# A change to a kernel

A Trainium2 kernel in raw Bass. Each change is traced through the code before it is run; then its result is given, and at the end why.

## The inputs

From the reference program:

~~~python
D_MODEL = 1024
BATCH = 1
SEQ = 512
DEPTH = 2
N_MEM = 256
N_MIXERS = 2
N_GLA = (DEPTH + 1) // 2
N_CONV = DEPTH // 2
GLA_HEADS = 4
GLA_DK = 128
GLA_DV = 256
GLA_QK = GLA_HEADS * GLA_DK
GLA_V = GLA_HEADS * GLA_DV
GLA_GATE_RANK = 16
GLA_GATE_NORM = 16.0
GLA_CHUNK = 64
CONV_CH = D_MODEL
CONV_WIDTH = 31
MEM_HEADS = 4
MEM_DH = 128
MEM_W = MEM_HEADS * MEM_DH
D_FF = 2816
ALPHA = (2 * DEPTH) ** 0.25
BETA = (8 * DEPTH) ** -0.25
LN_EPS = 1e-5
RMS_EPS = 1e-6
GLA_IN = 2 * GLA_QK + 2 * GLA_V + GLA_GATE_RANK + MEM_W
GLA_OUT_IN = GLA_V + MEM_W
CONV_IN = 2 * CONV_CH + MEM_W
CONV_OUT_IN = CONV_CH + MEM_W
kernel_name = "hybrid_gla_conformer_deepnorm_memory"
_drawn_inputs = setup_inputs
def setup_inputs(seed: int = 0) -> dict:
    key = jax.random.key(seed)
    ks = jax.random.split(key, 20)
    nrm = lambda k, shape, s: jax.random.normal(k, shape, jnp.float32) * s
    return {
        "x": nrm(ks[0], (BATCH, SEQ, D_MODEL), 1.0),
        "mem": nrm(ks[1], (BATCH, N_MEM, D_MODEL), 1.0),
        "ln_g": 1.0 + nrm(ks[2], (DEPTH, 3, D_MODEL), 0.01),
        "ln_b": nrm(ks[3], (DEPTH, 3, D_MODEL), 0.01),
        "ffn1_w_gu": nrm(ks[4], (DEPTH, D_MODEL, 2 * D_FF), D_MODEL ** -0.5),
        "ffn1_w_down": nrm(ks[5], (DEPTH, D_FF, D_MODEL), BETA * D_FF ** -0.5),
        "ffn2_w_gu": nrm(ks[6], (DEPTH, D_MODEL, 2 * D_FF), D_MODEL ** -0.5),
        "ffn2_w_down": nrm(ks[7], (DEPTH, D_FF, D_MODEL), BETA * D_FF ** -0.5),
        "mem_w_kv": nrm(ks[8], (DEPTH, D_MODEL, 2 * MEM_W), D_MODEL ** -0.5),
        "gla_w_in": nrm(ks[9], (N_GLA, D_MODEL, GLA_IN), D_MODEL ** -0.5),
        "gla_w_gate2": nrm(ks[10], (N_GLA, GLA_GATE_RANK, GLA_QK), GLA_GATE_RANK ** -0.5),
        "gla_b_gate": nrm(ks[11], (N_GLA, GLA_QK), 0.01),
        "gla_g_onorm": 1.0 + nrm(ks[12], (N_GLA, GLA_DV), 0.01),
        "gla_w_out": nrm(ks[13], (N_GLA, GLA_OUT_IN, D_MODEL), BETA * GLA_OUT_IN ** -0.5),
        "conv_w_in": nrm(ks[14], (N_CONV, D_MODEL, CONV_IN), D_MODEL ** -0.5),
        "conv_w_dw": nrm(ks[15], (N_CONV, CONV_WIDTH, CONV_CH), CONV_WIDTH ** -0.5),
        "conv_b_dw": nrm(ks[16], (N_CONV, CONV_CH), 0.01),
        "conv_ln_g": 1.0 + nrm(ks[17], (N_CONV, CONV_CH), 0.01),
        "conv_ln_b": nrm(ks[18], (N_CONV, CONV_CH), 0.01),
        "conv_w_out": nrm(ks[19], (N_CONV, CONV_OUT_IN, D_MODEL), BETA * CONV_OUT_IN ** -0.5),
    }
def setup_inputs(seed=0):
    import zlib
    import numpy as np
    out = dict(_drawn_inputs(seed))
    spreads = {}
    factors = {'gla_w_gate2': 3.108,
     'gla_b_gate': 24.252,
     'gla_g_onorm': 55.629,
     'conv_b_dw': 8.0,
     'conv_ln_g': 53.668,
     'conv_ln_b': 54.165,
     'mem': 3.328,
     'mem_w_kv': 3.24}
    for name, (base, spread) in spreads.items():
        noise = np.random.default_rng([zlib.crc32(name.encode()), seed]).standard_normal(out[name].shape)
        drawn = base * np.exp(spread * noise) if base else spread * noise
        out[name] = __import__('jax').numpy.asarray(drawn.astype(out[name].dtype))
    for name, factor in factors.items():
        out[name] = (out[name] * factor).astype(out[name].dtype)
    return out
~~~

## The kernel

This version passes the check below. Parts that the changes do not touch are left out, as marked.

~~~python
from contextlib import ExitStack
import concourse.bass as bass
from concourse import mybir
ALU = mybir.AluOpType
ACT = mybir.ActivationFunctionType
F32 = mybir.dt.float32
F32R = mybir.dt.float32r
I32 = mybir.dt.int32
AX_X = mybir.AxisListType.X
P = 128
SEQ = 512
D = 1024
DK = D // P
TB = SEQ // P
NMEM = 256
MB = NMEM // P
FF = 2816
FK = FF // P
HEADS = 4
DKH = 128
CHUNK = 64
NCH = SEQ // CHUNK
RANK = 16
WIDTH = 31
PAD = WIDTH - 1
DEPTH = 2
ALPHA = (2 * DEPTH) ** 0.25
LN_EPS = 1e-5
RMS_EPS = 1e-6
GATE_NORM = 16.0
MEM_SCALE = P ** -0.5
GLA_SCALE = DKH ** -0.5
OUT_K = 12
ALIGN = 112
ROW_G, ROW_B = 0, DEPTH * 3 * DK
ROW_BDW = 2 * ROW_B
ROW_CG, ROW_CB = ROW_BDW + DK, ROW_BDW + 2 * DK
ROW_GATE = ROW_BDW + 3 * DK
ROW_ONORM = ROW_GATE + HEADS
ROWS = ROW_ONORM + 2
KV_N = 0
N_FFN = FK + 16
FFN_N = [8, 70, 108, 168]
GLA_N, GLA_OUT_N = 46, 62
CONV_N, CONV_OUT_N = 146, 160
DIAG_N = CONV_N + 10
N_CHUNKS = 206
DOWN_K = [4, 4, 7, 7]
A_K, B_K = 4, 8
PE_C = 6
EARLY = 9
CONV_BLOCK = [0, 1, 2, 3, None, None, 6, 7, 4, 5]
TAP_BLOCK = [0, 2, 4]
GLU_BLOCK = [0, 1, 2, 3, 6, 7, 4, 5]
# ... lines 55 to 61 stand in the diff
SUMMED = FK - 2 * PLAIN
KEPT = 6
UP_BANKS = [(2, 3), (6, 7)]
LN_FFN = [0, 2, 3, 6]
LN_GLA_OUT, LN_CONV, LN_CONV_OUT = 1, 4, 5
LN_ROW = {0: 0, 1: 1, 2: 2, 3: 3, 5: 4, 6: 5}
HALVED = [6, 4, 6, 6, DK, 4, 6]
UNIT = [0, 2, 4, 6, 8, 9, 11]
HALF = SEQ // 2
def before(counts):
    return [sum(counts[:i]) for i in range(len(counts))]
Y_BASE = before(HALVED)
ACC_BASE = before([d - 1 for d in HALVED])
HALF_BASE = before([2 * (DK - d) for d in HALVED])
EVEN_BASE = before([6, 8, 6, 6, 0, 8, 6])
DOWN_BANKS = [(0, 1), (6, 7), (2, 3), ((0, 1), (6, 4))]
OUT_BANKS = [(0, 1), (2, 3), ((0, 1, 2, 3), (0, 1, 2, 3))]
FIN_BANK = [7, 6, 4, 7]
ROW_BANK = [(2, 3), (0, 1)]
LAST_ROWS = [(0, 0, 0, 4), (0, 1, 0, 4), (1, 0, 0, 4), (1, 1, 0, 2), (1, 1, 2, 2)]
def half_no(ln, h, d):
    return HALF_BASE[ln] + (DK - HALVED[ln]) * h + d - HALVED[ln]
def half_even(ln, h, d):
    first = HALVED[ln]
    return EVEN_BASE[ln] + first // 2 + (DK - first) * h + (d - first) // (1 + h) + 1
def x_base(ln, h=1):
    return DK * (UNIT[ln] + h + 1)
def tokens(ln, h):
    return slice(0, SEQ) if HALVED[ln] == DK else slice(HALF * h, HALF * h + HALF)
def blocks(ln, h):
    return range(TB) if HALVED[ln] == DK else range(2 * h, 2 * h + 2)
RES_BASE = [0, 16, 32, 48, 64, 64, 80]
RES_PER = 2
def gated_by(f, i):
    return PER_FFN * f + (2 * i if isinstance(i, int) and i < PLAIN else 4 * i - 2 * PLAIN)
def summed(f, i, g):
    return SUMMED * f - 2 * PLAIN + 2 * i + g
def build(nc, a, out):
    kv_dram = nc.dram_tensor("kv_scratch", (DEPTH, P, 2048), F32, kind="Internal").ap()
    diag_dram = nc.dram_tensor("diag_scratch", (len(TAPS_K), 2, P, 8, 2 * P), F32, kind="Internal").ap()
    lo_dram = nc.dram_tensor("lo_scratch", (EARLY, P, 8, 256), F32, kind="Internal").ap()
    with ExitStack() as ctx:
        def sem(name):
            return ctx.enter_context(nc.semaphore(name))
        def views(*specs):
            got = []
            with ExitStack() as part:
                for n, (name, shape, dt) in enumerate(specs):
                    got.append(part.enter_context(nc.sbuf_tensor(name, shape, dt)))
            return got
        def sb(name, shape, dt=F32):
            return ctx.enter_context(nc.sbuf_tensor(name, shape, dt))
        w_tap_hi = sb("w_tap_hi", [P, 2 * WIDTH], F32R)
        w_tap_lo = sb("w_tap_lo", [P, 2 * WIDTH], F32R)
        tiny = sb("tiny", [P, 72])
        prm = sb("prm", [P, ROWS])
        w_dw = sb("w_dw", [P, DK * WIDTH])
        ident = sb("ident", [P, P])
        ones = sb("ones", [P, P])
        small = sb("small", [P, 16])
        exp_last = sb("exp_last", [P, HEADS, NCH])
        align = sb("align", [P, ALIGN])
        xhi = sb("xhi", [P, DK, SEQ], F32R)
# ... lines 125 to 131 left out
        diag_tmp, = views(("diag_tmp", [P, 8, 2 * P], F32R))
# ... lines 133 to 202 left out
            sem(n) for n in ("rows_loaded", "first_loaded", "consts", "gate_w_loaded"))
        x_loaded = [sem("x_loaded0"), sem("x_loaded1")]
        mem_loaded = [sem("mem_loaded0"), sem("mem_loaded1")]
        raw_loaded = [sem("raw_loaded0"), sem("raw_loaded1")]
        hi_ready, lo_ready, w_used = sem("hi_ready"), sem("lo_ready"), sem("w_used")
        tr_done, tr_evac = sem("tr_done"), sem("tr_evac")
        mem_hi_ready, mem_ready = sem("mem_hi_ready"), sem("mem_ready")
        kv_evac, kv_stored, kv_loaded, first_hi, first_lo = (
            sem(n) for n in ("kv_evac", "kv_stored", "kv_loaded", "first_hi", "first_lo"))
        silu_done, mul_done, h_hi_done, h_done = (
            sem(n) for n in ("silu_done", "mul_done", "h_hi_done", "h_done"))
        y_even, y_evac, res_done, u0_ready, u_acc, q_acc, sq_done = (
            sem(n) for n in ("y_even", "y_evac", "res_done", "u0_ready", "u_acc", "q_acc", "sq_done"))
        shift_mm, shift_ready, stats_mm, stat_step, var_ready, rs_ready, rstd_diag, mean_mm, rstd_mm = (
            sem(n) for n in ("shift_mm", "shift_ready", "stats_mm", "stat_step", "var_ready",
                             "rs_ready", "rstd_diag", "mean_mm", "rstd_mm"))
        y_half, u_half, sq_half, q_half = (sem(n) for n in ("y_half", "u_half", "sq_half", "q_half"))
        centred, normed, affine_done, x_hi_ready, x_ready = (
            sem(n) for n in ("centred", "normed", "affine_done", "x_hi_ready", "x_ready"))
        gla_evac, z_mm, gate_act, gate_in, gate_chain, exps, prods = (
            sem(n) for n in ("gla_evac", "z_mm", "gate_act", "gate_in", "gate_chain",
                             "exps", "prods"))
        scores_mm, max_done, neg_max_done, p_exp, inv_done, p_norm, pt_mm, pt_evac, mo_mm, mo_hi_done, mo_done = (
            sem(n) for n in ("scores_mm", "max_done", "neg_max_done", "p_exp", "inv_done", "p_norm",
                             "pt_mm", "pt_evac", "mo_mm", "mo_hi_done", "mo_done"))
        kdt_mm, kdt_evac, att_mm, att_evac, ds_mm, state_done, o_mm, o_read, ss_done = (
            sem(n) for n in ("kdt_mm", "kdt_evac", "att_mm", "att_evac", "ds_mm", "state_done",
                             "o_mm", "o_read", "ss_done"))
        reset_done, att_clear, tap_init = sem("reset_done"), sem("att_clear"), sem("tap_init")
        rms_mm, rms_var, rms_rs, rms_diag, rms_bcast, y_scaled, y_ready, y_hi_done, y_done, gla_masks = (
            sem(n) for n in ("rms_mm", "rms_var", "rms_rs", "rms_diag", "rms_bcast", "y_scaled",
                             "y_ready", "y_hi_done", "y_done", "gla_masks"))
        diag_built, diag_stored = sem("diag_built"), sem("diag_stored")
        diag_loaded = [sem("diag_loaded0"), sem("diag_loaded1")]
        early_loaded, early_hi_done, early_done, early_stored = (
            sem(n) for n in ("early_loaded", "early_hi_done", "early_done", "early_stored"))
        conv_lo_loaded = [sem("conv_lo_loaded0"), sem("conv_lo_loaded1")]
        w_sum, ex_hi_ready, ex_lo_ready, part_mm, part_done, t_sum, t_hi_ready, t_ready = (
            sem(n) for n in ("w_sum", "ex_hi_ready", "ex_lo_ready", "part_mm", "part_done", "t_sum", "t_hi_ready", "t_ready"))
        conv_evac, glu_done, taps_done, conv_pad, tap_split, cin_hi_done, cin_done = (
            sem(n) for n in ("conv_evac", "glu_done", "taps_done", "conv_pad", "tap_split",
                             "cin_hi_done", "cin_done"))
        fin_mm, fin_act, fin_dve, out_stored = (sem(n) for n in ("fin_mm", "fin_act", "fin_dve", "out_stored"))
        gain_loaded, fin_rows, rows_centred, b_hi_done = (
            sem(n) for n in ("gain_loaded", "fin_rows", "rows_centred", "b_hi_done"))
        second_loaded, second_hi, second_lo = (sem(n) for n in ("second_loaded", "second_hi", "second_lo"))
        third_hi, third_lo, fin_pool = sem("third_hi"), sem("third_lo"), sem("fin_pool")
        block = ctx.enter_context(nc.Block())
        @block.sync
        def _(sp):
            def load(n, s, src, free=None):
                if not isinstance(n, int) or n >= 2:
                    if free is None:
                        sp.wait_ge(lo_ready, n - 1)
                    else:
                        sp.wait_ge(hi_ready, free)
                sp.dma_start(raw[:, s, 0:src.shape[1], 0:src.shape[2]], src).then_inc(raw_loaded[s], 16)
            def cols(w, c0, width=256):
                return w[:, :, bass.ds(c0, width)]
            def ffn(f):
                layer, which = divmod(f, 2)
                w_gu = a["ffn1_w_gu" if which == 0 else "ffn2_w_gu"][layer].rearrange("(k p) n -> p k n", p=P)
                w_dn = a["ffn1_w_down" if which == 0 else "ffn2_w_down"][layer].rearrange("(k p) n -> p k n", p=P)
                n0 = FFN_N[f]
                def diagonal_store(d):
                    sp.wait_ge(diag_built, d + 1)
                    sp.dma_start(diag_dram[d // 2, d % 2], diag_tmp[:, :, :].bitcast(F32)).then_inc(diag_stored, 16)
                if f == 0:
                    for i in range(FK // 2):
                        load(n0 + 2 * i, 0, cols(w_gu, i * 256))
                        if i in (1, 2):
                            diagonal_store(2 * i - 2)
# ... lines 275 to 282 stand in the diff
                        load(n0 + 2 * i + 1, 1, cols(w_gu, i * 256 + FF))
                    def early_load(e):
                        sp.dma_start(early_raw[:, :, :], cols(w_conv[:, 4 * (f - 1):4 * f, :], e * 256 + 256)).then_inc(early_loaded, 16)
                    def early_store(e):
                        to = lo_dram[bass.ds(e, 1), :, 4 * (f - 1):4 * f, :].rearrange("e p k n -> p (e k) n")
# ... lines 288 to 296 stand in the diff
                            gate_and_up(i)
                            sp.wait_ge(early_done, EARLY * (f - 1) + i - 1)
                            early_store(i - 3)
                            early_load(i - 2)
                    else:
                        with sp.Fori(0, FK // 2) as i:
                            gate_and_up(i)
                n0 += FK
                def down_loads(p, cs):
                    for c in cs:
                        k, kc = sum(DOWN_K[:c]), DOWN_K[c]
                        load(n0 + 4 * p + c, c % 2, cols(w_dn[:, k:k + kc, :], p * 256))
                down_loads(0, (0, 1))
                if f in (1, 2):
# ... lines 311 to 320 stand in the diff
                kc = TAPS_K[g]
                sp.wait_ge(w_used, DIAG_N + g - 1)
                for half, to in enumerate((whi, wlo)):
                    sp.dma_start(to[:, g % 2, 0:kc, :].bitcast(F32), diag_dram[g, half, :, 0:kc, :]).then_inc(diag_loaded[g % 2], 16)
            def out_proj(w, n0, free=None):
                w = w.rearrange("(k p) n -> p k n", p=P)
                wa, wb = w[:, B_K:B_K + A_K, :], w[:, 0:B_K, :]
                load(n0, 0, cols(wa, 0), free)
                load(n0 + 1, 1, cols(wa, 256), free)
                if free is not None:
                    diagonals(2)
                    diagonals(3)
                load(n0 + 2, 0, cols(wb, 0))
                load(n0 + 3, 1, cols(wb, 256))
                load(n0 + 4, 0, cols(wa, 512))
                load(n0 + 5, 1, cols(wa, 768))
                load(n0 + 6, 0, cols(wb, 512))
                load(n0 + 7, 1, cols(wb, 768))
            def load_parameters():
                r0 = 0
                for name, rows in (("ln_g", DEPTH * 3 * DK), ("ln_b", DEPTH * 3 * DK), ("conv_b_dw", DK),
                                   ("conv_ln_g", DK), ("conv_ln_b", DK), ("gla_b_gate", HEADS), ("gla_g_onorm", 2)):
                    src = a[name]
                    src = (src.rearrange("l w (k p) -> (l w k) p", p=P) if len(src.shape) == 3
                           else src.rearrange("l (k p) -> (l k) p", p=P))
                    sp.dma_start(rows_in[r0:r0 + rows, :], src).then_inc(rows_loaded, 16)
                    r0 += rows
                sp.dma_start(dw_in[:, :], a["conv_w_dw"][0]).then_inc(rows_loaded, 16)
            mem = a["mem"][0].rearrange("(b p) d -> p b d", p=P)
            w0 = a["mem_w_kv"][0].rearrange("(k p) n -> p k n", p=P)
            for i in range(2):
                half = slice(4 * i, 4 * i + 4)
                sp.dma_start(mem_in[:, :, i * 512:(i + 1) * 512], mem[:, :, i * 512:(i + 1) * 512]).then_inc(mem_loaded[i], 16)
                sp.dma_start(raw[:, 0, half, :], w0[:, half, 0:256]).then_inc(raw_loaded[0] if i else first_loaded, 16)
            x_rows = a["x"][0].rearrange("(b p) d -> p b d", p=P)
            sp.dma_start(raw[:, 1, 0:4, :], w0[:, 0:4, 256:512]).then_inc(second_loaded, 16)
            sp.dma_start(raw[:, 1, 4:8, :], w0[:, 4:8, 256:512]).then_inc(raw_loaded[1], 16)
            for n in range(2, 8):
                w = a["mem_w_kv"][n // 4].rearrange("(k p) n -> p k n", p=P)
                load(KV_N + n, n % 2, cols(w, n % 4 * 256))
                if n in (5, 6):
                    i = n - 5
                    sp.dma_start(xin[:, :, i * 512:(i + 1) * 512], x_rows[:, :, i * 512:(i + 1) * 512]).then_inc(x_loaded[i], 16)
            load_parameters()
            ffn(0)
            w = a["gla_w_in"][0].rearrange("(k p) n -> p k n", p=P)
            n = GLA_N
            load(n, 0, cols(w, 3088))
            load(n + 1, 1, cols(w, 3344))
            load(n + 2, 0, cols(w[:, 0:4, :], 3072, RANK))
            load(n + 3, 1, cols(w[:, 4:8, :], 3072, RANK))
            sp.wait_ge(x_ready, x_base(LN_FFN[0]) + DK)
            sp.wait_ge(kv_stored, 64)
            sp.dma_start(kv_of[0], kv_dram[0]).then_inc(kv_loaded, 16)
            with sp.Fori(0, 6) as i:
                load(n + 4 + 2 * i, 0, cols(w, i * 512))
                load(n + 5 + 2 * i, 1, cols(w, i * 512 + 256))
            out_proj(a["gla_w_out"][0], GLA_OUT_N)
            ffn(1)
            ffn(2)
            w = a["conv_w_in"][0].rearrange("(k p) n -> p k n", p=P)
            n = CONV_N
            def conv_load(j, free=None):
                if CONV_BLOCK[j] is None:
                    load(n + j, j % 2, cols(w, 2 * D + 256 * (j - 4)), free)
# ... lines 386 to 391 left out
                for g in range(2):
                    sp.dma_start(raw[:, j % 2, :, g * P:(g + 1) * P],
                                 cols(w, g * D + c * P, P)).then_inc(raw_loaded[j % 2], 16)
# ... lines 395 to 408 left out
            sp.wait_ge(diag_stored, 16 * 2 * len(TAPS_K))
# ... lines 410 to 432 left out
        def _(pool):
# ... lines 434 to 437 left out
            def split_lo_blocks(n, s, kc=8, after_dve=False):
# ... lines 439 to 441 left out
                lo_blocks(wlo[:, s], raw[:, s], whi[:, s], range(kc)).then_inc(lo_ready, 1)
            def split_lo(n, s, kc=8, width=256, after_dve=False):
# ... lines 444 to 446 left out
                nc.gpsimd.tensor_tensor(wlo[:, s, 0:kc, 0:width], raw[:, s, 0:kc, 0:width],
                                        whi[:, s, 0:kc, 0:width].bitcast(F32), ALU.subtract).then_inc(lo_ready, 1)
# ... lines 449 to 453 left out
                    lo_blocks(to[:, 1, A_K * i:A_K * i + A_K, :], raw[:, i], to[:, 0, A_K * i:A_K * i + A_K, :],
                              range(A_K)).then_inc(lo_ready, 1)
            def lo_of(base, ks, tok, lo, hi):
                for k in ks:
                    pool.wait_ge(x_hi_ready, base + k + 1)
                    if base:
                        pool.wait_ge(affine_done, base - DK + k + 1)
                    nc.gpsimd.tensor_tensor(lo[:, k, tok], u[:, k, tok], hi[:, k, tok].bitcast(F32),
                                            ALU.subtract).then_inc(x_ready, 1)
            def rsqrt(ln, h):
                part = slice(blocks(ln, h)[0], blocks(ln, h)[-1] + 1)
                pool.wait_ge(var_ready, UNIT[ln] + h + 1)
                nc.gpsimd.tensor_tensor(rs[:, part], var[:, part], minus_half[:, part], ALU.pow).then_inc(rs_ready, 1)
            def norm(ln):
                rsqrt(ln, 0)
                lo_of(x_base(ln, 0), range(DK), tokens(ln, 0), xlo, xhi)
                rsqrt(ln, 1)
                lo_of(x_base(ln, 1), range(DK), tokens(ln, 1), xlo, xhi)
            def weight_sums(f, i, s):
                q = summed(f, i, s)
                pool.wait_ge(raw_loaded[s], 16 * (FFN_N[f] // 2 + (3 if f == 3 else 1) + i))
                if not isinstance(q, int) or q >= 2:
                    pool.wait_ge(ex_lo_ready, 2 * q - 2)
                w = raw[:, s, :, :]
                a11, a12, a21, a22 = w[:, 0:4, 0:P], w[:, 4:8, 0:P], w[:, 0:4, P:2 * P], w[:, 4:8, P:2 * P]
                nc.gpsimd.tensor_tensor(s12[s][:, 0], a21, a22, ALU.add).then_inc(w_sum, 1)
                pool.wait_ge(w_sum, 4 * q + 1)
                nc.gpsimd.tensor_tensor(s12[s][:, 1], s12[s][:, 0], a11, ALU.add).then_inc(w_sum, 1)
                nc.gpsimd.tensor_tensor(a21, a21, a11, ALU.add).then_inc(w_sum, 1)
                pool.wait_ge(w_sum, 4 * q + 2)
                if not isinstance(q, int) or q >= 1:
                    pool.wait_ge(ex_lo_ready, 2 * q - 1)
                nc.gpsimd.tensor_tensor(s4, a12, s12[s][:, 1], ALU.add).then_inc(w_sum, 1)
            def all_weight_sums(f):
                pool.wait_ge(t_ready, 4 * f + 4)
                with pool.Fori(PLAIN, FK // 2) as i:
                    weight_sums(f, i, 0)
                    weight_sums(f, i, 1)
            nc.gpsimd.memset(ones[:, :], 1.0).then_inc(consts, 1)
            nc.gpsimd.memset(ident[:, :], 0.0).then_inc(consts, 1)
            pool.wait_ge(consts, 2)
            nc.gpsimd.affine_select(out=ident[:, :], in_=ident[:, :], compare_op=ALU.not_equal, fill=1.0,
                                    base=0, pattern=[[-1, P]], channel_multiplier=1).then_inc(consts, 1)
            nc.gpsimd.memset(minus_half, -0.5).then_inc(consts, 1)
            lo_of(0, range(DK), slice(0, SEQ), xlo, xhi)
            pool.wait_ge(tap_split, 1)
            nc.gpsimd.tensor_tensor(w_tap_lo[:, :], w_dw[:, PE_C * WIDTH:(PE_C + 2) * WIDTH], w_tap_hi[:, :].bitcast(F32),
                                    ALU.subtract).then_inc(tap_split, 1)
            pool.wait_ge(tap_split, 2)
            def diagonal(i):
                g, kc = i // 2, TAPS_K[i // 2]
                if i:
                    pool.wait_ge(diag_stored, 16 * i)
                values = (w_tap_lo if i % 2 else w_tap_hi)[:, :].bitcast(F32).rearrange("p (t j) -> p j t", t=2)
                for t in range(2):
                    last = nc.gpsimd.tensor_tensor(
                        diag_tmp[:, 0:kc, t * P:(t + 1) * P],
                        ident[:, :].rearrange("p (a c) -> p a c", a=1).to_broadcast([P, kc, P]),
                        values[:, sum(TAPS_K[:g]):sum(TAPS_K[:g]) + kc, t:t + 1].to_broadcast([P, kc, P]), ALU.mult)
                last.then_inc(diag_built, 1)
            for d in range(3):
                diagonal(d)
            pool.wait_ge(t_ready, 4)
# ... lines 517 to 525 stand in the diff
            pool.wait_ge(gla_masks, 1)
            m = att_mask.rearrange("p (b i) -> p b i", b=TB)
            nc.gpsimd.affine_select(out=m, in_=m, compare_op=ALU.is_ge, fill=0.0, base=0,
                                    pattern=[[0, TB], [1, P]], channel_multiplier=-1).then_inc(gla_masks, 1)
            pool.wait_ge(gla_masks, 2)
            nc.gpsimd.memset(m[0:CHUNK, :, CHUNK:P], 0.0).then_inc(gla_masks, 1)
            for s in range(2):
                pool.wait_ge(hi_ready, GLA_N + 2 + s + 1)
                pool.wait_ge(lo_ready, GLA_N + 2 + s)
                nc.gpsimd.tensor_tensor(whi[:, s, 0:4, RANK:2 * RANK], raw[:, s, 0:4, 0:RANK],
                                        whi[:, s, 0:4, 0:RANK].bitcast(F32), ALU.subtract).then_inc(lo_ready, 1)
            split_lo(GLA_N + 5, 1, after_dve=True)
            with pool.Fori(1, 5) as i:
                split_lo(GLA_N + 4 + 2 * i, 0)
                split_lo(GLA_N + 5 + 2 * i, 1)
            split_lo_blocks(GLA_N + 14, 0)
            split_lo_blocks(GLA_N + 15, 1)
            pool.wait_ge(rms_var, 1)
            nc.gpsimd.tensor_tensor(rms_r, rms_v, minus_half, ALU.pow).then_inc(rms_rs, 1)
            split_lo_blocks(GLA_OUT_N, 0, A_K)
            split_lo_blocks(GLA_OUT_N + 1, 1, A_K)
            split_lo_blocks(GLA_OUT_N + 3, 1, B_K, after_dve=True)
# ... lines 548 to 553 stand in the diff
            norm(LN_FFN[2])
            nc.gpsimd.memset(conv_in[:, :, 0:PAD], 0.0).then_inc(conv_pad, 1)
            pool.wait_ge(hi_ready, CONV_OUT_N + 3)
            pool.wait_ge(lo_ready, CONV_OUT_N + 2)
            lo_blocks(wlo[:, 0], raw[:, 0], whi[:, 0], range(2))
            rsqrt(LN_CONV, 0)
            pool.wait_ge(rstd_diag, UNIT[LN_CONV] + 1)
            lo_blocks(wlo[:, 0], raw[:, 0], whi[:, 0], range(2, B_K)).then_inc(lo_ready, 1)
            pool.wait_ge(raw_loaded[1], 16 * (CONV_OUT_N // 2 + 4))
            pool.wait_ge(mo_mm, 2 * HEADS)
            nc.gpsimd.tensor_copy(b_hi_c[:, :, :], raw[:, 1, :, :]).then_inc(b_hi_done, 1)
            pool.wait_ge(b_hi_done, 1)
            pool.wait_ge(w_used, DIAG_N + len(TAPS_K))
            lo_blocks(b_lo_c, raw[:, 1], b_hi_c, range(8)).then_inc(lo_ready, 1)
            spare_lo_parts(LN_CONV_OUT, CONV_OUT_N)
            split_lo_blocks(CONV_OUT_N + 7, 1, B_K, after_dve=True)
            norm(LN_CONV_OUT)
            all_weight_sums(3)
            rsqrt(LN_FFN[3], 0)
            rsqrt(LN_FFN[3], 1)
            pool.wait_ge(rs_ready, UNIT[LN_FFN[3]] + 2)
            pool.wait_ge(gain_loaded, 64)
            pool.wait_ge(rows_centred, 1)
            rows = out_tok[:, 0:4, 2, :]
            nc.gpsimd.tensor_tensor(rows, rows, rs[:, 2:3].rearrange("p (a b) -> p a b", a=1).to_broadcast([P, 4, P]),
                                    ALU.mult).then_inc(fin_pool, 1)
            pool.wait_ge(fin_pool, 1)
            nc.gpsimd.tensor_tensor(rows, rows, offset[0].rearrange("p (k e) -> p k e", k=4), ALU.add).then_inc(fin_pool, 1)
        @block.scalar
        def _(act):
            def split_hi(turn, s, kc=8, width=256, late=False, used=None):
                n = 2 * turn + s
                if isinstance(n, int) and n >= N_CHUNKS:
                    return
                if not isinstance(n, int) or n >= 2:
                    act.wait_ge(w_used, n - 1 if used is None else used)
                loads = turn + 1 if not isinstance(turn, int) or n < DIAG_N else turn + 3
                if late:
                    loads = turn + 3
                elif isinstance(n, int) and CONV_N <= n < DIAG_N:
                    loads += sum(c is not None for c in CONV_BLOCK[s:n - CONV_N + 1:2])
                act.wait_ge(raw_loaded[s], 16 * loads)
                nc.scalar.copy(whi[:, s, 0:kc, 0:width], raw[:, s, 0:kc, 0:width]).then_inc(hi_ready, 1)
            def extra_hi(f, i, s):
                q = summed(f, i, s)
                act.wait_ge(w_sum, 4 * q + 4)
                nc.scalar.copy(ex_hi[s][:, 2], s4).then_inc(ex_hi_ready, 1)
                nc.scalar.copy(ex_hi[s][:, 0:2], s12[s][:, :, :, :]).then_inc(ex_hi_ready, 1)
            def next_hi(f, i, s):
                last = isinstance(i, int) and i == FK // 2 - 1
                if not isinstance(i, int) or PLAIN <= i + 1 < FK // 2:
                    act.wait_ge(w_sum, 4 * summed(f, i + 1, s) + 4)
                split_hi(FFN_N[f] // 2 + i + 1, s, DOWN_K[s] if last else 8, late=f == 3)
            def h_hi_parts(f, ks):
                for k in ks:
                    nc.scalar.copy(h_hi[:, k, :], hid[:, k, :]).then_inc(h_hi_done, 1)
            def ffn_pair(f, i):
                by_sums = not isinstance(i, int) or i >= PLAIN
                sums_next = not isinstance(i, int) or PLAIN <= i + 1 < FK // 2
                act.wait_ge(w_used, FFN_N[f] + 2 * i + 1)
                next_hi(f, i, 0)
                if not isinstance(i, int) or f + i > 0:
                    act.wait_ge(mul_done, gated_by(f, i))
# ... lines 617 to 823 left out
            def step(j, kc=8, width=256):
                act.wait_ge(w_used, GLA_N + j + 1)
                split_hi(t0 + (j + 2) // 2, j % 2, kc, width)
# ... lines 827 to 920 left out
            def conv_step(j, kc=8):
                act.wait_ge(w_used, CONV_N + j + 1)
                split_hi(t0 + (j + 2) // 2, j % 2, kc)
            def gated(j):
                n, b = GLU_EVAC.index(2 * (j + 1)), 2 * (j % 2)
# ... lines 926 to 958 left out
            act.sem_inc(hi_ready, len(TAPS_K))
# ... lines 960 to 996 left out
        def _(dve):
            def split_lo(n, s, kc=8, width=256):
# ... lines 999 to 1001 left out
                nc.vector.tensor_tensor(wlo[:, s, 0:kc, 0:width], raw[:, s, 0:kc, 0:width],
                                        whi[:, s, 0:kc, 0:width].bitcast(F32), ALU.subtract).then_inc(lo_ready, 1)
# ... lines 1004 to 1140 left out
                add_square(ln, 2 * p + 1, 1)
            def half_block(ln, h, d, n_used, coef, banks):
                tok, no = tokens(ln, h), half_no(ln, h, d)
                dve.wait_ge(res_done, RES_BASE[ln] + RES_PER * (d + 1))
                if h == 1 and d % 2:
                    dve.wait_ge(w_used, n_used - (DK - 1 - d) // 2)
                else:
                    dve.wait_ge(y_even, half_even(ln, h, d))
                nc.vector.scalar_tensor_tensor(out=u[:, d, tok], in0=bank[banks[h][d - HALVED[ln]]][:, tok], scalar=coef,
                                               in1=u[:, d, tok], op0=ALU.mult, op1=ALU.add).then_inc(y_half, 1)
                if d == HALVED[ln]:
                    dve.wait_ge(u_acc, ACC_BASE[ln] + HALVED[ln] - 1)
                else:
                    dve.wait_ge(u_half, no)
                dve.wait_ge(y_half, no + 1)
                nc.vector.tensor_tensor(usum[:, tok], usum[:, tok], u[:, d, tok], ALU.add).then_inc(u_half, 1)
            def half_square(ln, h, d):
                tok, no = tokens(ln, h), half_no(ln, h, d)
                if d == HALVED[ln]:
                    dve.wait_ge(q_acc, ACC_BASE[ln] + HALVED[ln] - 1)
                else:
                    dve.wait_ge(q_half, no)
                dve.wait_ge(sq_half, no + 1)
                nc.vector.tensor_tensor(qsum[:, tok], qsum[:, tok], sq[d % 2][:, tok], ALU.add).then_inc(q_half, 1)
            def norm_by_halves(ln, n_used, coef, banks, n):
                if n is not None:
                    split_lo(n, 0)
                half_block(ln, 0, 6, None, coef, banks)
                half_block(ln, 0, 7, None, coef, banks)
                half_square(ln, 0, 6)
                half_square(ln, 0, 7)
                norm(ln, 0)
                half_block(ln, 1, 6, None, coef, banks)
                half_block(ln, 1, 7, n_used, coef, banks)
                half_square(ln, 1, 6)
                half_square(ln, 1, 7)
                if n is None:
                    last_rows(ln)
                    return
                split_lo(n + 1, 1)
                norm(ln, 1)
            def spare_split_lo(n):
                dve.wait_ge(hi_ready, n + 1)
                dve.wait_ge(lo_ready, n)
                nc.vector.tensor_tensor(spare_lo[:, 0:DOWN_K[2], :], raw[:, 0, 0:DOWN_K[2], :],
                                        spare_hi[:, 0:DOWN_K[2], :].bitcast(F32), ALU.subtract).then_inc(lo_ready, 1)
            def residual_ffn(f, ln, n0):
                if 0 < f < 3:
                    dve.wait_ge(early_stored, 16 * (EARLY * f + 1))
                for p in range(4):
                    if p == 0:
                        split_lo(n0 + 1, 1, DOWN_K[1])
                        h_lo_parts(f, range(KEPT, 14))
                    if p == 3:
                        spare_split_lo(n0 + 14)
                    else:
                        split_lo(n0 + 4 * p + 2, 0, DOWN_K[2])
                    if p == 0:
                        h_lo_parts(f, range(14, FK))
                    split_lo(n0 + 4 * p + 3, 1, DOWN_K[3])
                    if p < 3:
                        split_lo(n0 + 4 * p + 4, 0, DOWN_K[0])
                        if p == 2:
# ... lines 1204 to 1210 stand in the diff
            def residual_out(ln, n0):
                residual_pair(ln, 0, n0 + 3, 1.0, OUT_BANKS[0], scaled=(0,) if ln == LN_CONV_OUT else ())
                split_lo(n0 + 6, 0)
                residual_pair(ln, 1, n0 + 4, 1.0, OUT_BANKS[1])
                for h in range(2):
                    for d in (4, 6):
                        if h == 0:
                            scaled_x(ln, d)
                            scaled_x(ln, d + 1)
                        half_block(ln, h, d, n0 + 8, 1.0, OUT_BANKS[2])
                        half_block(ln, h, d + 1, n0 + 8, 1.0, OUT_BANKS[2])
                        half_square(ln, h, d)
                        half_square(ln, h, d + 1)
                        if h and d == 4:
                            split_lo(n0 + 8, 0)
                    if h:
                        split_lo(n0 + 9, 1)
                    norm(ln, h)
            def statistics(ln, h):
                unit, bs = UNIT[ln] + h, blocks(ln, h)
                part, c0, nb = slice(bs[0], bs[-1] + 1), 2 * bs[0], len(bs)
                dve.wait_ge(stats_mm, unit + 1)
                nc.vector.tensor_scalar(mean_sq[:, c0:c0 + 2 * nb], bank[5][:, c0:c0 + 2 * nb], 1.0 / D, None,
                                        ALU.mult).then_inc(stat_step, 1)
                dve.wait_ge(stat_step, 3 * unit + 1)
                nc.vector.tensor_tensor(sq_mean[:, part], mean_sq[:, c0:c0 + nb], mean_sq[:, c0:c0 + nb],
                                        ALU.mult).then_inc(stat_step, 1)
                dve.wait_ge(stat_step, 3 * unit + 2)
                nc.vector.tensor_tensor(var[:, part], mean_sq[:, c0 + nb:c0 + 2 * nb], sq_mean[:, part],
                                        ALU.subtract).then_inc(stat_step, 1)
                dve.wait_ge(stat_step, 3 * unit + 3)
                nc.vector.tensor_scalar(var[:, part], var[:, part], 0.0, LN_EPS, ALU.max, ALU.add).then_inc(var_ready, 1)
            def last_rows(ln):
                unit = UNIT[ln] + 1
                statistics(ln, 1)
                dve.wait_ge(gain_loaded, 64)
                for n in range(4):
                    j, b = divmod(n, 2)
                    dve.wait_ge(fin_rows, n + 1)
                    nc.vector.scalar_tensor_tensor(out=out_tok[:, 4 * j:4 * j + 4, 2 + b, :],
                                                   in0=bank[ROW_BANK[b][j]][:, :].rearrange("p (k e) -> p k e", k=4),
                                                   scalar=mean_sq[:, 4 + b:5 + b], in1=gain[j].rearrange("p (k e) -> p k e", k=4),
                                                   op0=ALU.subtract, op1=ALU.mult).then_inc(rows_centred, 1)
                dve.wait_ge(rs_ready, unit + 1)
                for j, b, k0, kn in LAST_ROWS[1:]:
                    rows = out_tok[:, 4 * j + k0:4 * j + k0 + kn, 2 + b, :]
                    dve.wait_ge(rows_centred, 2 * j + b + 1)
                    nc.vector.scalar_tensor_tensor(out=rows, in0=rows, scalar=rs[:, 2 + b:3 + b],
                                                   in1=offset[j].rearrange("p (k e) -> p k e", k=4)[:, k0:k0 + kn, :],
                                                   op0=ALU.mult, op1=ALU.add).then_inc(fin_dve, 1)
            def c_low(ks):
                for k in ks:
                    dve.wait_ge(x_hi_ready, x_base(LN_CONV, 0) + k + 1)
                    dve.wait_ge(affine_done, x_base(LN_CONV, 0) - DK + k + 1)
                    nc.vector.tensor_tensor(c_lo[:, k, :], u[:, k, :], c_hi[:, k, :].bitcast(F32),
                                            ALU.subtract).then_inc(x_ready, 1)
            def norm(ln, h):
                unit, tok, bs = UNIT[ln] + h, tokens(ln, h), blocks(ln, h)
                part = slice(bs[0], bs[-1] + 1)
                statistics(ln, h)
                def centre(k):
                    nc.vector.scalar_tensor_tensor(out=u[:, k, tok], in0=mean_at(ln), scalar=-1.0 / D, in1=u[:, k, tok],
                                                   op0=ALU.mult, op1=ALU.add).then_inc(centred, 1)
# ... lines 1274 to 1487 left out
            def after_diagonals():
                dve.sem_inc(lo_ready, 7 + len(TAPS_K))
            def taps(i, between, lag=0):
                at = {}
                for pos in range(WIDTH + lag):
                    for t, j in ((0, pos), (1, pos - lag)):
# ... lines 1494 to 1498 left out
                        if j == 0:
                            dve.wait_ge(glu_done, GLU_BLOCK.index(c) + 1)
# ... lines 1501 to 1532 left out
            def pe_blocks():
                dve.wait_ge(w_used, DIAG_N + len(TAPS_K))
# ... lines 1535 to 1579 left out
        def _(pe):
# ... lines 1581 to 1696 left out
            def seven_products(f, i, g):
# ... lines 1698 to 1700 left out
                def weight(rows, cols):
                    return whi[:, g, rows, cols], wlo[:, g, rows, cols]
# ... lines 1703 to 1723 left out
            def down_pair(f, p):
                ln, n = LN_FFN[f], FFN_N[f] + FK + 4 * p
                k0 = 0
                for c, kc in enumerate(DOWN_K):
                    pe.wait_ge(lo_ready, n + c + 1)
                    if p == 0:
                        pe.wait_ge(h_done, FK * f + k0 + kc)
# ... lines 1731 to 1734 left out
                    for t in range(2):
                        for k in range(k0, k0 + kc):
# ... lines 1737 to 1742 left out
                    k0 += kc
# ... lines 1744 to 2040 left out
            for h in range(HEADS):
# ... lines 2042 to 2049 left out
                for e in range(2):
# ... lines 2051 to 2053 left out
                    cols = slice(h * 256 + e * P, h * 256 + (e + 1) * P)
                    for b in range(TB):
                        nc.tensor.matmul(to[:, b * P:(b + 1) * P], v_tok[:, b, cols], att[h % 2][:, b, :],
# ... lines 2057 to 2085 left out
            def diag_chunk(g, between=None):
# ... lines 2087 to 2090 left out
                for j in range(TAPS_K[g]):
                    tap = sum(TAPS_K[:g]) + j
# ... lines 2093 to 2192 left out
~~~

## The check

Each version is built for the chip and then run in the instruction-level simulator with its race detector on. The run must end, and the outputs must be finite and agree with the reference within bounds. A version can fail by a data race, a semaphore race, a deadlock, NaN or inf, wrong values, a read of memory that it has not written, or a refusal by the build. The simulator fills memory that was never written with NaN and refuses most reads of bytes that still belong to an earlier tile.

## Change 1, to the kernel above

~~~diff
--- before.py
+++ after.py
@@ -55,7 +55,7 @@
 GLU_EVAC = [2, 4, 6, 8, 14, 16, 18, 20]
 LATE = 3
 TAPS_K = [8, 8, 7, 7]
-DIAG_PAIR = [3, 5, 7]
+DIAG_DOWN = [3, 4]
 PE_TAPS = sum(TAPS_K)
 PLAIN = 2
 PER_FFN = 2 * FK - 2 * PLAIN
@@ -275,8 +275,6 @@
                         load(n0 + 2 * i + 1, 1, cols(w_gu, i * 256 + FF))
                         if i == 1:
                             diagonal_store(1)
-                        if i - 1 in DIAG_PAIR:
-                            diagonal_store(3 + DIAG_PAIR.index(i - 1))
                 else:
                     def gate_and_up(i):
                         load(n0 + 2 * i, 0, cols(w_gu, i * 256))
@@ -288,9 +286,20 @@
                         sp.dma_start(to, early_lo[:, :, :].bitcast(F32)).then_inc(early_stored, 16)
                     w_conv = a["conv_w_in"][0].rearrange("(k p) n -> p k n", p=P)
                     if f < 3:
+                        d = DIAG_DOWN[-1] + 1
                         gate_and_up(0)
-                        gate_and_up(1)
-                        gate_and_up(2)
+                        if f == 1:
+                            load(n0 + 2, 0, cols(w_gu, 256))
+                            diagonal_store(d)
+                            load(n0 + 3, 1, cols(w_gu, 256 + FF))
+                            diagonal_store(d + 1)
+                            load(n0 + 4, 0, cols(w_gu, 512))
+                            diagonal_store(d + 2)
+                            load(n0 + 5, 1, cols(w_gu, 512 + FF))
+                            sp.wait_ge(diag_stored, 16 * 2 * len(TAPS_K))
+                        else:
+                            gate_and_up(1)
+                            gate_and_up(2)
                         sp.wait_ge(x_ready, x_base((LN_GLA_OUT, LN_FFN[1])[f - 1]) + DK)
                         early_load(0)
                         with sp.Fori(3, FK // 2) as i:
@@ -311,10 +320,10 @@
                     sp.wait_ge(early_done, EARLY * f + 1)
                     early_store(EARLY - 1)
                 if f == 0:
-                    diagonal_store(6)
+                    diagonal_store(DIAG_DOWN[0])
                 down_loads(0, (2, 3))
                 if f == 0:
-                    diagonal_store(7)
+                    diagonal_store(DIAG_DOWN[1])
                 with sp.Fori(1, 4) as p:
                     down_loads(p, range(4))
             def diagonals(g):
@@ -517,9 +526,7 @@
             for i in range(PLAIN, FK // 2):
                 weight_sums(0, i, 0)
                 weight_sums(0, i, 1)
-                if i in DIAG_PAIR:
-                    diagonal(3 + DIAG_PAIR.index(i))
-            for d in (6, 7):
+            for d in DIAG_DOWN:
                 diagonal(d)
             norm(LN_FFN[0])
             nc.gpsimd.memset(att_mask, 1.0).then_inc(gla_masks, 1)
@@ -548,6 +555,8 @@
             spare_lo_parts(LN_GLA_OUT, GLA_OUT_N)
             split_lo_blocks(GLA_OUT_N + 7, 1, B_K, after_dve=True)
             norm(LN_GLA_OUT)
+            for d in range(DIAG_DOWN[-1] + 1, 2 * len(TAPS_K)):
+                diagonal(d)
             all_weight_sums(1)
             norm(LN_FFN[1])
             all_weight_sums(2)
@@ -1204,7 +1213,7 @@
                             for d in range(4, DK):
                                 scaled_x(ln, d)
                         if f == 0 and p == 0:
-                            dve.wait_ge(diag_stored, 16 * 2 * len(TAPS_K))
+                            dve.wait_ge(diag_stored, 16 * (DIAG_DOWN[-1] + 1))
                         residual_pair(ln, p, n0 + 4 * p + 4, 0.5, DOWN_BANKS[p], (n0 + 4 * p + 5, 1, DOWN_K[1]),
                                       (4, 5) if p == 2 else ())
                 norm_by_halves(ln, n0 + 16, 0.5, DOWN_BANKS[3], n0 + 16 if f < 3 else None)
~~~

### Trace

1. Hunks, in order.
- Constants: `DIAG_PAIR = [3, 5, 7]` becomes `DIAG_DOWN = [3, 4]`.
- SP, `ffn(0)` gate/up loop: stores 3, 4, 5 go, each with its `diag_built` wait and `diag_stored` increment.
- SP, `f == 1`: stores 5, 6, 7 are interleaved with weight loads n0+2..n0+5, then `sp.wait_ge(diag_stored, 128)` precedes `early_load(0)`.
- SP, `ffn(0)` down phase: stores 6, 7 become 3, 4.
- Pool, first FFN: `diagonal(3..5)` leave the weight-sum loop; the pair after it becomes 3, 4.
- Pool: `diagonal(5..7)` are added between `norm(LN_GLA_OUT)` and `all_weight_sums(1)`.
- DVE, `residual_ffn(0)`: the `diag_stored` wait drops from 128 to 80.

2. Counts. `diagonal(i)` waits `diag_stored >= 16*i` and adds 1 to `diag_built`; `diagonal_store(d)` waits `diag_built >= d+1` and adds 16. Pool order: 0, 1, 2, 3, 4, then 5, 6, 7. SP order: 0 (i=1), 1 (i=1), 2 (i=2), 3, 4, then 5, 6, 7. Build 3 waits 48, store 3 waits 4; build 5 waits 80, store 5 waits 6; build 7 waits 112, store 7 waits 8 and brings the count to 128. The Trainium skill, "DMA: Bandwidth & Descriptors", warns that two DMAs in flight on one semaphore can fill each other's count. Here store d+1 issues only after build d+1, which waited for store d's full 16, so one store is in flight at a time.

3. Moved loads. `FFN_N[1] = 70`. `gate_and_up(1)` loaded 72 into slot 0 at column 256 and 73 into slot 1 at 256+FF; `gate_and_up(2)` loaded 74 at 512 and 75 at 512+FF. The four new `load` calls match in number, slot and column, so `raw_loaded` totals are unchanged. `diagonal_store` is defined before the `if f == 0`, so the name exists for f = 1.

4. Cycle in the first FFN? Removing three stores removes SP waits `diag_built >= 4, 5, 6` from the gate/up loop, and three Pool waits from the weight-sum loop. Down phase: SP loads 30, 31, waits `diag_built >= 4`, stores 3, loads 32 (`lo_ready >= 31`) and 33 (`>= 32`), waits `diag_built >= 5`, stores 4. Build 3 needs store 2, issued at i=2. Build 4 needs store 3, issued before load 32. DVE at p=0 runs `split_lo(31)`, `split_lo(32)`, `split_lo(33)`, `split_lo(34)` and then waits 80. Load 34 comes right after store 4 and needs `lo_ready >= 33`, given by `split_lo(32)`. Every link resolves, and 80 is exactly the total reached in this phase.

5. Cycle in the second FFN? Load 72 waits `lo_ready >= 71`: split 70, made by DVE in `residual_out` (`split_lo(n0 + 8, 0)`, n0 = 62). Store 5 waits for build 5, after Pool's `norm(LN_GLA_OUT)`. That norm needs `var_ready`, `x_hi_ready` and `affine_done`. DVE's `split_lo(71, 1)` precedes `norm(ln, 1)` and needs load 71, issued already in `gate_and_up(0)`. ACT's `ffn_pair(1, 0)` calls `next_hi` for chunks 72 and 73; chunk 73 sits behind store 5. It follows `w_used >= 71`, which needs PE to have consumed chunk 70 with the normalised x; the ACT lines placing the affine step before `ffn_pair` are left out. On printed lines, nothing the Pool norm waits for needs load 73.
Load 74 waits `lo_ready >= 73` (split 72), load 75 waits 74 (split 73); neither split is among Pool's printed lines after the norm. Pool's `all_weight_sums(1)` starts at i=2 with `raw_loaded[0] >= 16*(35+1+2)`, load 74, after build 7. Build 7 needs store 6, issued before load 74; store 7 needs build 7 only. No instruction waits on a later one of its own queue.

6. SP's new wait 128 needs store 7, issued two statements earlier. It orders `early_load(0)` into `early_raw` after the last read of `diag_tmp`. Its presence suggests these overlap, since `views` releases each tensor on return. `early_lo` and the early hi part are written after `early_loaded`, hence also after store 7. The later `sp.wait_ge(diag_stored, 128)` before `diagonals` is still met, and `diag_dram` is first read in the conv phase.

7. What else shares `diag_tmp`'s bytes? It is [128, 8, 256] four-byte elements, 8192 bytes per partition, made by `views` at line 132, after `xhi`. The neighbouring allocations, lines 125 to 131 and 133 to 202, are left out. The old DVE wait sat just before `residual_pair(ln, 0, ...)`, which points to a buffer written from the residual onward, such as `u`, `usum`, `qsum` or `sq`, lying on those bytes. The question is whether builds 5 to 7 collide with that buffer.
Before build 5: Pool's `lo_of` waits `x_hi_ready` and `affine_done` for all eight blocks of both halves, and `rsqrt(ln, 1)` waits `var_ready`, which follows `stats_mm`. So PE's statistics reads, DVE's sums, ACT's affine writes and hi copies of `u` precede build 5 through semaphores.
Pool's own neighbour is the last `lo_of` subtract reading `u[:, 7, tok]`. Build 5's only wait, 80, was met long before. The Trainium skill, "GPSIMD Engine Reference", says each core handles its own 16 partitions and begins the next instruction after finishing its share of the previous one. Both instructions are partition-local, but no wait or drain between them orders this write-after-read.
After build 7 and store 7: `residual_ffn(1)` opens with `dve.wait_ge(early_stored, 16*(9+1))`. Those stores are issued by SP after the new wait 128, so DVE's residual writes follow store 7. The writers of `u` behind `res_done` are left out.

8. Gate/up buffers of FFN 1. `weight_sums` writes `s12`, `s4`, `raw`; `ex_hi`, `hid`, `h_hi` are written by ACT and DVE. In the old code builds 3, 4, 5 ran inside FFN 0's weight-sum loop at i = 3, 5, 7, with `s12`, `s4`, `raw`, `ex_hi` and `hid` in use there. A buffer on the same bytes would have been corrupted by those builds, so these are disjoint from `diag_tmp`.

9. Operands and first reads. Build 5: g=2, kc=7, taps 16..22 of `w_tap_lo`; build 7: g=3, taps 23..29, below 31. `w_tap_hi`, `w_tap_lo` and `ident` are persistent `sb` tensors in SBUF, legal for GpSimd. Each store reads all 8 rows although kc=7 writes 7. For d = 4, row 7 holds build 3's data. For d = 5, 6, 7 row 7 was last written under the name `diag_tmp` by build 3, before the GLA phase. If another view wrote those bytes since, the store reads bytes of another tile, and the simulator may refuse it. Whether any view covers row 7 (bytes 7168 to 8191) is decided in the omitted allocations. `diagonals(g)` loads only `0:kc`, so values are unaffected.

10. Weighing. Counts balance, no cycle appears, the loads are equivalent, and the moved builds are fenced by the norm's waits before and by `diag_stored >= 128` and `early_stored >= 160` after. No fault is certain on printed lines. Possible ones, in order: the read of row 7 in store 5 if it was overwritten under another name, then a race between build 5 and an aliased buffer. The riskiest new access is that store of `diag_tmp` in FFN 1; its ordering is closed by `sp.wait_ge(diag_built, d + 1)` and the new wait 128. The forecast is a narrow pass.

Verdict before the run: it passes the check (chance of passing: 57 in 100).

### Result

The version read memory that it had not written, or went out of bounds.

~~~text
RuntimeError: Attempt to read data for sbuf tensor diag_tmp (id: 25) accessed memory that's potentially conflicting with
  - scratch (line 113, 
~~~

## Trying a fix

Step 9 found this fault: the message, cut after `scratch (line 113,`, names a read of `diag_tmp` conflicting with `scratch`, likely row 7 in store 5. The store must read only the `TAPS_K[d // 2]` rows built; mending `diagonal_store` covers stores 4 to 7 at once.

~~~diff
--- before.py
+++ after.py
@@ -267,5 +267,6 @@
                 def diagonal_store(d):
                     sp.wait_ge(diag_built, d + 1)
-                    sp.dma_start(diag_dram[d // 2, d % 2], diag_tmp[:, :, :].bitcast(F32)).then_inc(diag_stored, 16)
+                    kc = TAPS_K[d // 2]
+                    sp.dma_start(diag_dram[d // 2, d % 2, :, 0:kc, :], diag_tmp[:, 0:kc, :].bitcast(F32)).then_inc(diag_stored, 16)
                 if f == 0:
                     for i in range(FK // 2):
~~~

Builds 4 to 7 write rows 0 to 6 over both column halves, so each store now reads exactly what its build wrote. `diagonals(g)` loads only `0:kc`, so the unwritten DRAM row stays unread, and the counts stay at 16 per store. The remaining risk is a race on rows 0 to 6 between the moved builds and `scratch`, whose users are left out; a pass is more likely than not. Chance of passing: 72 in 100.

The patched version passed the check.

The run confirms that storing only the built rows clears the message and leaves outputs within bounds; the patched version was not run on a chip. That the refused read was row 7 of store 5 was a guess at left-out lines: the run fits it but does not single out the store. The patch cures the fault at its access, adds no wait and gives up no part of the change.

## Why change 1 failed

The check's own rule decides: most reads of bytes that still belong to another tile are refused, this store's read among them, whether or not its data is used later. Before the change, `dve.wait_ge(diag_stored, 16 * 2 * len(TAPS_K))` put all eight full-width stores ahead of the first residual. By the code, only the checker objects to this read (chip not run): `diagonals(g)` loads only `0:kc`, so the stray row is never consumed.

The trace in hindsight. Step 9 described the unwritten row and left its fate to the omitted allocations. Step 10 went wrong in weighing: it forecast "a narrow pass", resting on "closed by `sp.wait_ge(diag_built, d + 1)` and the new wait 128". Those waits order accesses; they do not make row 7 belong to `diag_tmp`.

Steps 6 and 7 had already inferred reuse of these bytes from two printed guards, the old DVE wait and the new SP wait before `early_load(0)`. With `views` releasing each tensor, that made an overwrite likely and a refused read the better forecast.

The second suspicion, a race at build 5, concerns order that the patched version leaves unchanged, and the simulator's race detector reported nothing there.

To carry over. When a partial refill of a buffer that shares bytes with other tensors moves past their use, compare the extent each reader reads with the extent just rewritten. Semaphore order does not close a read of rows left to another tensor.
